# A change to a kernel

A Trainium2 kernel in Tile. Each change is traced through the code before it is run; then its result is given, and at the end why.

## The inputs

From the reference program:

~~~python
D_MODEL = 1024
BATCH = 1
SEQ = 1024
DEPTH = 1
GRID_W = 64
D_MIX = D_MODEL
EPS = 1e-6
CONV_W = 256
CONV_K = 3
NA_HEADS = 4
NA_DH = 64
NA_W = NA_HEADS * NA_DH
NA_KH = 8
NA_KW = 16
GDN_HEADS = 4
GDN_DK = 128
GDN_DV = 128
GDN_W = GDN_HEADS * GDN_DV
GDN_CONV_K = 3
GDN_CHUNK = 64
GDN_QKV = 2 * GDN_HEADS * GDN_DK + GDN_W
IN_SPLITS = (CONV_W, CONV_W, CONV_W, NA_W, NA_W, NA_W, GDN_QKV, GDN_W, 2 * GDN_HEADS, 2 * GDN_HEADS)
D_IN = 3 * CONV_W + 3 * NA_W + GDN_QKV + GDN_W + 4 * GDN_HEADS
N_GROUPS = 4
EXPERTS_PER_GROUP = 8
N_EXPERTS = N_GROUPS * EXPERTS_PER_GROUP
TOP_K = 2
D_EXPERT = 512
MOE_BLOCK = 256
kernel_name = "hybrid_parallel_conv_na_gdn_hmoe_encoder"
~~~

The reference program's inputs, by name, type and shape:

~~~text
x: float32 [1, 1024, 1024]
c: float32 [1, 1024]
norm_mix_w: float32 [1, 1024]
norm_ffn_w: float32 [1, 1024]
w_ada: float32 [1, 1024, 6144]
b_ada: float32 [1, 6144]
w_in: float32 [1, 1024, 3600]
conv_a_w: float32 [1, 3, 256]
na_rpb: float32 [1, 4, 15, 31]
gdn_conv_w: float32 [1, 3, 1536]
gdn_a_log: float32 [1, 2, 4]
gdn_dt_bias: float32 [1, 2, 4]
gdn_norm_w: float32 [1, 128]
w_out: float32 [1, 1024, 1024]
router_group_w: float32 [1, 1024, 4]
router_group_b: float32 [1, 4]
router_expert_w: float32 [1, 1024, 32]
router_expert_b: float32 [1, 32]
expert_w1: float32 [1, 32, 1024, 512]
expert_w3: float32 [1, 32, 1024, 512]
expert_w2: float32 [1, 32, 512, 1024]
final_norm_w: float32 [1024]
~~~

## The kernel

This version passes the check below. Parts that the changes do not touch are left out, as marked.

~~~python
from contextlib import ExitStack
import numpy as np
import concourse.bass as bass
import concourse.tile as tile
from concourse import mybir
F32 = mybir.dt.float32
F32R = mybir.dt.float32r
I32 = mybir.dt.int32
AF = mybir.ActivationFunctionType
OP = mybir.AluOpType
AX = mybir.AxisListType
PSUM = bass.MemoryType.PSUM
P = 128
T = 1024
# ... lines 15 to 30 left out
def _body(ctx, tc, nc, I, O):
    pe, act, dve, pool, sp = nc.tensor, nc.scalar, nc.vector, nc.gpsimd, nc.sync
# ... lines 33 to 43 left out
    M = {n: ident if not i else masks[:, i - 1] if i < 4 else emasks[:, i - 4] for i, n in enumerate(MASKS)}
# ... lines 45 to 47 left out
    def split(hi, lo, src):
        return act.copy(hi, src), dve.tensor_sub(lo, src, hi.bitcast(F32))
    half = const.tile([P, 8], F32, name="half")
    dve.memset(half, -0.5)
    dram = ctx.enter_context(tc.tile_pool(name="dram", bufs=1, space=bass.MemoryType.DRAM))
    def rsqrt_col(dst, src, scale, eps):
        n = src.shape[-1]
        t = small.tile([P, n], F32, name=f"rs{n}", tag=f"rs{n}")
        dve.tensor_scalar(t, src, scale, eps, op0=OP.mult, op1=OP.add)
# ... lines 57 to 75 left out
    qkv_d = dram.tile([12, P, T], F32, name="qkv_d")
# ... lines 77 to 98 left out
    def rounds(*threads, until=None):
        live = list(threads)
        left = list(threads if until is None else until)
        while left:
            for g in list(live):
                if next(g, live) is live:
# ... lines 105 to 111 left out
    def fast(g, n):
        for i, _ in enumerate(g):
# ... lines 114 to 128 left out
    def wload(kind, i, q=sp):
        src = win[kind][i]
        _, nk, n = src.shape
        w = wview(F32, "wr", nk, n)
        q.dma_start(w.rearrange("p k n -> p (k n)"), src.rearrange("p k n -> p (k n)"))
# ... lines 134 to 170 left out
    def x_turn(t, xn, xnT):
        for h in range(2):
# ... lines 173 to 175 left out
            act.copy(xnT[:, 4 * h:4 * h + 4, t % 4 * P:(t % 4 + 1) * P], pt)
# ... lines 177 to 193 left out
    for i in range(2):
        acc = st.tile([P, D], F32, name=f"acc{i}")
        for k in range(KT):
# ... lines 197 to 201 left out
            if i == 0 and k == 2:
                sp.dma_start(iota, I["iota"].to_broadcast([P, P]))
# ... lines 204 to 248 left out
    def tick():
        for g in list(behind):
            if next(g, behind) is behind:
# ... lines 252 to 301 left out
    def tok_first(ws, evac):
        n_ = ws[0][0].shape[-1]
        for ts in ((0, 1, 2), (3,), (4, 5, 6), (7,)):
            pss = [psm.tile([P, 512], F32, name="mm") for t in ts]
            for k in range(KT):
                wh, wl = ws[k // 4]
                for t, ps in zip(ts, pss):
                    for i, (a, b) in enumerate(((hl, wh), (hh, wl), (hh, wh))):
# ... lines 310 to 313 left out
    def zero_fill():
# ... lines 315 to 317 left out
        for c in range(NT):
            sp.dma_start(t_d[c].rearrange("a (p i f) -> (a p) i f", i=8, f=129), zt[:, None, :].to_broadcast([P, 8, 129]))
            yield
    def late_rows():
# ... lines 322 to 332 left out
        for n, (i, h, k, dst, nm) in enumerate(todo):
            c = slice(h * 512, (h + 1) * 512)
# ... lines 335 to 362 left out
    def gates():
        yield from _gates(nc, tc, I, lt, psl, M, ga_sb, par, asc, ones, g_d, ga_d, gb_d, cols, totc)
        for a in range(2):
            p = slice(64 * a, 64 * a + 64)
# ... lines 367 to 369 left out
    def evac_v(t, ps):
        act.copy(v_sb[:, t], ps[:, :256])
        dve.tensor_copy(ga_sb[:, t], ps[:, 256:272])
    def evac_q(hp, h, ps):
        c = slice(h * 512, (h + 1) * 512)
        for j in range(2):
            src = ps[64 * j:64 * j + 64]
            q = qs[2 * hp + j]
            act.activation(q[0:64, c], src, AF.Copy, scale=0.125)
            dve.scalar_tensor_tensor(q[64:128, c], src, 0.125, q[0:64, c].bitcast(F32),
                                     op0=OP.mult, op1=OP.subtract)
    def evac_k(hp, h, ps):
        c = slice(h * 512, (h + 1) * 512)
        for j in range(2):
            src = ps[64 * j:64 * j + 64]
            ka, kb = k1[2 * hp + j], k2[2 * hp + j]
            act.copy(ka[0:64, c], src)
            act.copy(ka[64:128, c], src)
            dve.tensor_sub(kb[0:64, c], src, ka[0:64, c].bitcast(F32))
            dve.tensor_sub(kb[64:128, c], src, ka[0:64, c].bitcast(F32))
    held = {}
# ... lines 391 to 399 left out
    def evac_gq(i, h, ps):
        x = padded(i) if h == 0 else held["x"]
        act.copy(x[:, 1 + h * 512:1 + (h + 1) * 512], ps)
        if h == 1:
# ... lines 404 to 408 left out
            sp.dma_start(qkv_d[i], t1)
    def evac_cc(m, h, ps):
        if h == 0:
            held["cc"] = gx.tile([P, T], F32, name="t1")
        act.copy(held["cc"][:, h * 512:(h + 1) * 512], ps)
# ... lines 414 to 418 left out
    def evac_cb(m, h, ps):
        c = slice(h * 512, (h + 1) * 512)
# ... lines 421 to 453 left out
    def na_scores(hp, b, j, bias, nb, psn):
        inner = 2 <= b <= 5
        nk = 576 if inner else 512
        kn = nk // 2
# ... lines 458 to 460 left out
        for g in range(2):
            kc = slice(rs * 64 + g * kn, rs * 64 + (g + 1) * kn)
            pe.matmul(s[:, g, :kn], qs[h][:, b * P:(b + 1) * P], k1[h][:, kc], start=True, stop=False)
            pe.matmul(s[:, g, :kn], qs[h][:, b * P:(b + 1) * P], k2[h][:, kc], start=False, stop=True)
        pv = nb.tile([P, 576], F32, name="pr")[:, :nk]
        nm = small.tile([P, 1], F32, name="nm")
        dve.tensor_tensor_reduce(out=pv.rearrange("p (a b) -> p a b", a=2), in0=s[:, :, :kn],
# ... lines 468 to 476 left out
    def na_thread(hp, nb, psn):
# ... lines 478 to 481 left out
        for it in todo + [None]:
# ... lines 483 to 487 left out
                cur = it, na_scores(hp, b, j, bias[j], nb, psn)
            yield
            if prev:
                (hp, b, j), (pv, nk, rs) = prev
                nch = (nk + P - 1) // P
                if j == 0:
                    po = psn.tile([P, 2, P], F32, name="po")
                pT = nb.tile([P, 5, P], F32, name="pT")
                pt = psn.tile([P, 4, P], F32, name="pt")
                for c in range(4):
                    pe.transpose(pt[:, c], pv[:, c * P:(c + 1) * P], ident)
                act.copy(pT[:, 0:4], pt)
                if nch == 5:
                    pe.transpose(po[:64, 1], pv[:, 512:576], ident)
                    act.copy(pT[:64, 4], po[:64, 1])
                yield
                for c in range(nch):
                    w = min(P, nk - c * P)
                    pe.matmul(po[64 * j:64 * j + 64, 0], v_sb[:w, rs // 2 + c, (2 * hp + j) * 64:(2 * hp + j + 1) * 64],
                              pT[:w, c], start=c == 0, stop=c == nch - 1)
                if j == 1:
                    yo = nb.tile([P, P], F32, name="yo")
                    act.copy(yo, po[:, 0])
                    sp.dma_start(yc_d[2 + hp, :, b * P:(b + 1) * P], yo)
            prev = cur
            yield
        na_done.append(hp)
    na_ready = []
    def begin(hp):
        def f(ws):
            while len(na_done) < hp:
                yield
            operands()
        return [], f
    def ready(hp):
        def f(ws):
            na_ready.append(hp)
            yield
        return [], f
    def p1():
        gq = [proj_feat(1536 + P * i, evac_gq, i) for i in range(12)]
        return proj(*(g for hp in range(2) for g in (begin(hp), *qk[hp], ready(hp), *gq[6 * hp:6 * hp + 6])))
    nb = nctx.enter_context(tc.tile_pool(name="nb", bufs=2, side="right"))
    psn = nctx.enter_context(tc.tile_pool(name="psn", bufs=1, space=PSUM, side="right"))
    behind += [gates(), zero_fill(), late_rows()]
    rounds(chain(p1(), every=2), chain(na_thread(0, nb, psn), na_thread(1, nb, psn)))
    while behind:
        tick()
    lctx.close()
    nctx.close()
    actx = ctx.enter_context(ExitStack())
    qctx = ctx.enter_context(ExitStack())
    g1p = qctx.enter_context(tc.tile_pool(name="g1p", bufs=1, side="right"))
    gq = qctx.enter_context(tc.tile_pool(name="gq", bufs=2, side="right"))
    psg = qctx.enter_context(tc.tile_pool(name="psg", bufs=2, space=PSUM, side="right"))
    gc = actx.enter_context(tc.tile_pool(name="gc", bufs=2))
    psc = actx.enter_context(tc.tile_pool(name="psc", bufs=3, space=PSUM))
    H4 = [P, 4, P]
    colv = cols.rearrange("p q (d h c) -> p q d h c", d=2, h=4)
    c2v = cc2.rearrange("p (u c) a -> p u c a", c=NT)
    gav, gbv = (x.rearrange("(u s) j -> u (s j)", s=16) for x in (ga_d, gb_d))
    def m4(n):
        return M[n][:, None, :].to_broadcast(H4)
    def b4(ap):
        return ap[:, :, None].to_broadcast(H4)
    def tr4(src, ps):
        p_ = ps.tile(H4, F32, name="g")
        for h in range(4):
            pe.transpose(p_[:, h], src[:, h], ident)
        return p_
    def mm4(lhsT, rhs, ps):
        p_ = ps.tile(H4, F32, name="g")
        for h in range(4):
            pe.matmul(p_[:, h], lhsT[:, h], rhs[:, h], start=True, stop=True)
        return p_
    def dense(ap):
        return bass.AP(tensor=ap.tensor, offset=ap.offset, ap=[[P, P], [HS, 4], [1, P]])
    def blocks(ap):
        return bass.AP(tensor=ap.tensor, offset=ap.offset, ap=[[16 * P + 16, 32], [P, 16], [1, 16]])
    def flat(t):
# ... lines 568 to 589 stand in the diff
        for h in range(4):
# ... lines 591 to 597 stand in the diff
        pq = tr4(f[:, 0:4], psg)
        for h in range(4):
            act.activation(sq, pq[:, h], AF.Square, accum_out=ssq[:, c, h:h + 1])
        yield
        vt = gq.tile(H4, F32, name="vt", bufs=1)
# ... lines 603 to 612 stand in the diff
        yield True
        X, L = R[:, 4:8], R[:, 0:4]
        dve.copy_predicated(L, ui4, X)
        dve.tensor_mul(L, mm4(kT, kT, psg), L)
        for h in range(4):
            dve.tensor_scalar_mul(X[:, h], L[:, h], colv[:, 1, 1, h, c:c + 1])
            dve.tensor_scalar_mul(L[:, h], L[:, h], colv[:, 1, 0, h, c:c + 1])
        dve.copy_predicated(L, ui4, X)
        sp.dma_start(dense(l_d[c, 0]), L)
        yield
        LT = R[:, 4:8]
        act.copy(LT, tr4(L, psg))
# ... lines 625 to 639 stand in the diff
        N = g1p.tile([P, 2, 16, 16], F32, name="N")
        for i, c in enumerate(cs):
            for a in range(2):
                sp.dma_start(N[32 * i:32 * i + 32, a], blocks(l_d[c, a]))
        W = g1p.tile([P, 2, 16, 16], F32, name="W")
        pool.memset(W, 0.0)
        Wf = W.rearrange("p a i j -> p a (i j)")
        pool.memset(Wf[:, :, 0:256:17], 1.0)
        pr = g1p.tile([P, 2, 15, 15], F32, name="prod")
        for i in range(1, 16):
            dve.tensor_tensor(pr[:, :, :i, :i], N[:, :, i, None, :i].to_broadcast([P, 2, i, i]),
                              W[:, :, :i, :i].rearrange("p a j c -> p a c j"), op=OP.mult)
            dve.tensor_reduce(W[:, :, i, :i], pr[:, :, :i, :i], axis=AX.X, op=OP.add)
            if i % 2:
                yield
        pool.memset(Wf[:, 1, 0:256:17], 0.0)
        Z = g1p.tile([P, 2, 16, 16], F32, name="Z")
        pool.tensor_add(Z[:, 0], W[:, 0], W[:, 1].rearrange("p i j -> p j i"))
        pool.tensor_add(Z[:, 1], W[:, 1], W[:, 0].rearrange("p i j -> p j i"))
        for i, c in enumerate(cs):
            for a in range(2):
                sp.dma_start(blocks(t_d[c, a]), Z[32 * i:32 * i + 32, a])
        done_b.update(cs)
        yield
    def prep_c(c):
        while c not in done_b:
            yield
        LT = gc.tile(H4, F32, name="LT")
        sp.dma_start(LT, dense(l_d[c, 1]))
        TT = gc.tile([P, 2, 4, P], F32, name="TT")
        for a in range(2):
            sp.dma_start(TT[:, a], dense(t_d[c, a]))
        yield
        for s in (16, 32, 64):
            BT = gc.tile(H4, F32, name="BT")
            D1 = gc.tile(H4, F32, name="D1")
            D2 = gc.tile(H4, F32, name="D2")
            pool.tensor_mul(BT, LT, m4(f"b{s}"))
            dve.tensor_mul(D1, TT[:, 0], m4(f"m{s}"))
            pool.tensor_mul(D2, TT[:, 1], m4(f"m{s}"))
            yield
            Y = gc.tile(H4, F32, name="Y")
            act.copy(Y, mm4(BT, D1, psc))
            yield
            if s < 64:
                dve.tensor_add(TT[:, 0], mm4(D2, Y, psc), TT[:, 0])
# ... lines 686 to 706 stand in the diff
    C = P
    mo = ctx.enter_context(tc.tile_pool(name="mo", bufs=1, side="right"))
    run = mo.tile([P, E], F32, name="run")
    dve.memset(run, 0.0)
    tab = mo.tile([P, 2, E], F32, name="tab")
    dve.memset(tab, 0.0)
    pos = mo.tile([P, 2, NT], F32, name="pos")
    eid = mo.tile([P, NT, 2], F32, name="eid")
    slot = mo.tile([P, NT, 2, 2], F32, name="slot")
    ix = mo.tile([P, E], I32, name="ix")
    nov = mo.tile([P, E], F32, name="nov")
    oend = mo.tile([P, E], F32, name="oend")
    novi = mo.tile([1, 1], I32, name="novi")
    bt = mo.tile([P, 1], F32, name="bt")
    oacc = mo.tile([P, NT, 4, P], F32, name="oacc")
    rows4 = oacc.rearrange("p (i t) h q -> p i (t h q)", i=4)
    g2row = rows4[:, 3]
    vctx = ctx.enter_context(ExitStack())
    vp = vctx.enter_context(tc.tile_pool(name="vp", bufs=1, side="right"))
    psr = vctx.enter_context(tc.tile_pool(name="psr", bufs=2, space=PSUM, side="right"))
    S = [None, None]
    at = [-1, -1]
    def visits(d):
        for s in range(NT):
            c = s if d == 0 else 7 - s
            while c not in done_c:
                yield
            u = lambda h: (d * 4 + h) * NT + c
            wd = []
            for i, n in ((4, "v"), (d, "t"), (3, "k"), (2, "m")):
                w = vp.tile(H4, F32, name=f"w{n}{d}")
                sp.dma_start(flat(w), w_d[c, i])
                wd.append(w)
            wv, wt, wk, wm = wd
            pool.tensor_mul(wm, wm, m4("li" if d else "ui"))
            if s:
                kT = vp.tile(H4, F32, name=f"k{d}")
                sp.dma_start(flat(kT), kn_d[c])
                qT = vp.tile(H4, F32, name=f"q{d}")
                sp.dma_start(qT, qkv_d[0:4, :, c * P:(c + 1) * P].rearrange("i p t -> p i t"))
                pk = mm4(kT, S[d], psr)
                for h in range(4):
                    dve.scalar_tensor_tensor(wv[:, h], pk[:, h], cols[:, 5, u(h):u(h) + 1], wv[:, h],
                                             op0=OP.mult, op1=OP.add)
                yield
                pq = mm4(qT, S[d], psr)
                o = oacc[:, c]
                for h in range(4):
                    qc = cols[:, 3, u(h):u(h) + 1]
                    if s < 4:
                        act.activation(o[:, h], pq[:, h], AF.Copy, scale=qc)
                    else:
                        dve.scalar_tensor_tensor(o[:, h], pq[:, h], qc, o[:, h], op0=OP.mult, op1=OP.add)
                yield
            vn = vp.tile(H4, F32, name=f"vn{d}")
            pv = mm4(wt, wv, psr)
            act.copy(vn, pv)
            if s < NT - 1:
                vd = vp.tile(H4, F32, name=f"vd{d}")
                dve.tensor_mul(vd, pv, b4(colv[:, 4, d, :, c]))
                yield
                pd = mm4(wk, vd, psr)
                if s == 0:
                    S[d] = vp.tile(H4, F32, name=f"S{d}")
                    act.copy(S[d], pd)
                else:
                    for h in range(4):
                        dve.scalar_tensor_tensor(S[d][:, h], S[d][:, h], totc[:, u(h):u(h) + 1], pd[:, h],
                                                 op0=OP.mult, op1=OP.add)
                yield
            pa = mm4(wm, vn, psr)
            if s == 0:
                act.copy(oacc[:, c], pa)
            else:
                dve.tensor_add(oacc[:, c], pa, oacc[:, c])
            at[d] = s
            yield
    vis = [visits(0), visits(1)]
    g1row = wp.tile([P, D], F32, name="g1row", bufs=1)
    sp.dma_start(g1row, g1_d.to_broadcast([P, D]))
# ... lines 787 to 806 left out
    dump("qkv", qkv_d)
# ... lines 808 to 821 left out
    sp.dma_start(gnw, I["gdn_nw"].to_broadcast([P, P]))
# ... lines 823 to 827 left out
    def row_loads():
        act.dma_start(a2row, a2_d.to_broadcast([P, D]))
        act.dma_start(b2row, b2_d.to_broadcast([P, D]))
        act.dma_start(rw, I["router_w"].rearrange("(k p) n -> p k n", p=P))
        act.dma_start(rb, I["router_b"].to_broadcast([P, 36]))
    def mixed(xt, k0, yh, yl, h):
        cs = slice(h * 512, (h + 1) * 512)
# ... lines 835 to 841 left out
        dve.tensor_add(xt[:, cs], po, xt[:, cs])
# ... lines 843 to 849 left out
    def route(c, i, lg, wq):
        def r(name, n=1, own=True):
            return wq.tile([P, n], F32, name=f"{name}{i}") if own else wqs.tile([P, n], F32, name=name)
        def first(w, src, mx, rev):
            m = r("m")
            dve.scalar_tensor_tensor(w, src, mx, rev, op0=OP.is_equal, op1=OP.mult)
# ... lines 856 to 866 left out
        dve.scalar_tensor_tensor(em.rearrange(g8, g=4), gw_[:, :, None].to_broadcast([P, 4, 8]), -1e30,
# ... lines 868 to 913 left out
    def first_half():
        for i, c in enumerate(order):
            tk = slice(c * P, (c + 1) * P)
            yc = fp.tile(H4, F32, name="fc", bufs=FB)
            sp.dma_start(yc, yc_d[:, :, tk].rearrange("k p t -> p k t"))
            xt = x2[c] = rc.tile([P, D], F32, name="x2", bufs=5)
            sp.dma_start(xt, I["x"][tk])
            yh, yl = (fp.tile(H4, F32R, name=n, bufs=FB) for n in ("fh", "fl"))
            cp = act.copy(yh, yc)
# ... lines 923 to 945 left out
    def second_half(c, i, wq):
        tk = slice(c * P, (c + 1) * P)
        z = wq.tile(H4, F32, name=f"z{i}")
        sp.dma_start(flat(z), z_d[c])
        pool.tensor_mul(z, z, gnw[:, None, :].to_broadcast(H4))
        while c not in started or min(at) < max(c, 7 - c):
            yield
        sq = wq.tile([P, P], F32, name=f"h{i}")
# ... lines 954 to 967 left out
        yh, yl = (wq.tile(H4, F32R, name=f"{n}{i}") for n in ("yh", "yl"))
# ... lines 969 to 972 left out
        for h in range(2):
            cs = slice(h * 512, (h + 1) * 512)
# ... lines 975 to 977 left out
            sp.dma_start(x2_d[tk, cs], xt[:, cs])
            act.activation(flat(z), xt[:, cs], AF.Square, accum_out=ss[:, h:h + 1])
# ... lines 980 to 982 left out
    def norm_route(c, i, wq):
        tk = slice(c * P, (c + 1) * P)
# ... lines 985 to 989 left out
        for h in range(2):
            cs = slice(h * 512, (h + 1) * 512)
            dve.scalar_tensor_tensor(xn[:, cs], xt[:, cs], rs, a2row[:, cs], op0=OP.mult, op1=OP.mult)
            (dve if c in order[-2:] else pool).tensor_add(xn[:, cs], xn[:, cs], b2row[:, cs])
        sp.dma_start(xn_d[tk], xn)
# ... lines 995 to 997 left out
        for g in range(2):
            pt = (psh or psw).tile(H4, F32, name="ht", bufs=2 if psh else 1)
            for j in range(4):
                pe.transpose(pt[:, j], xn[:, (4 * g + j) * P:(4 * g + j + 1) * P], ident)
            hT.append(wq.tile(H4, F32, name=f"hT{g}{i}"))
            act.copy(hT[g], pt)
            yield
        pl = psw.tile(H4, F32, name="ht")
# ... lines 1006 to 1011 left out
        if "x2" in O:
            sp.dma_start(O["lg"][:, c], lg)
            sp.dma_start(O["x2"][tk], xt)
            sp.dma_start(O["hf"][tk], xn)
# ... lines 1016 to 1029 left out
    def load_tile(src, q=sp):
        w = big_tile()
        flying.append(q.dma_start(w.rearrange("p k n -> p (k n)"), src).ins)
# ... lines 1033 to 1035 left out
    def load(src, q=sp):
        loaded.append(load_tile(src, q))
# ... lines 1038 to 1062 left out
    def prefetch():
# ... lines 1064 to 1075 left out
        sp.dma_start(g2row, g2_d.to_broadcast([P, D]))
    def together(*gs):
        live = list(gs)
        while live:
            for g in list(live):
                if next(g, live) is live:
# ... lines 1082 to 1119 left out
    def by_size():
# ... lines 1121 to 1131 left out
        act.copy(tabT, tt)
# ... lines 1133 to 1144 left out
        pe.matmul(ps[:, :E], ie.to_broadcast([E, P]), pm, start=True, stop=True)
# ... lines 1146 to 1159 left out
        pe.matmul(ps[:, :E], kc.to_broadcast([E, P]), ident[:E, :E], start=True, stop=True)
# ... lines 1161 to 1186 left out
    class Block:
# ... lines 1188 to 1211 left out
        def gated(self, n):
            if self.both:
                self.hc = ex.tile([P, KT, P], F32, name="xl").rearrange("p (i k) f -> p i k f", i=2)
                for i in range(2):
                    act.copy(self.hc[:, i].rearrange("p k f -> p (k f)"), self.hs[i])
# ... lines 1217 to 1242 left out
        def y(self, w, g):
            if g == 0 and self.yo is None:
# ... lines 1245 to 1261 left out
    def out_on_chip(b, weights, yo, hot, x2t):
        ys = []
        for g in range(2):
            b.y(weights(), g)
            yh, yl = (ex.tile([P, 512], F32R, name=n, tag="xh xl".split()[i]) for i, n in enumerate(("yh", "yl")))
# ... lines 1267 to 1276 left out
    def slots_of(ebs, ob):
# ... lines 1278 to 1282 left out
        for i, eb in enumerate(ebs):
            dve.tensor_scalar(on, eid, eb, None, op0=OP.is_equal)
            dve.tensor_mul(sl[:, :, :, i], slot, on[:, :, :, None].to_broadcast([P, NT, 2, 2]))
# ... lines 1286 to 1318 left out
    for p in range(E):
        places_.append([])
        for i, o in enumerate(range(0, room_of(p), C)):
# ... lines 1322 to 1332 left out
    def hidden(bs, weights, between=iter(())):
# ... lines 1334 to 1343 left out
        for n, b in enumerate(bs):
# ... lines 1345 to 1370 left out
    for p, bs in enumerate(places_):
# ... lines 1372 to 1376 left out
        if p == E - 2:
# ... lines 1378 to 1380 left out
            for i, b in enumerate(pair):
                b.yo = pyo[64 * i:64 * i + b.n]
        if p == E - 1:
            x2t = [big_tile() for _ in range(4)]
            fnw = big_tile().rearrange("p k n -> p (k n)")[:, :D]
            sp.dma_start(fnw, I["final_w"].to_broadcast([P, D]))
            hots = big_tile(F32R)
            for i, b in enumerate(pair):
# ... lines 1389 to 1398 left out
        for n, b in enumerate(bs):
            b.t(n)
    for i, xt in enumerate(x2t):
# ... lines 1402 to 1426 left out
    with tc.For_i(0, nv):
        sp.dma_start(g2row, g2_d.to_broadcast([P, D]))
# ... lines 1429 to 1444 left out
def _gates(nc, tc, I, gp, ps, M, ga_sb, par, asc, ones, g_d, ga_d, gb_d, cols, totc):
    pe, act, dve, pool, sp = nc.tensor, nc.scalar, nc.vector, nc.gpsimd, nc.sync
# ... lines 1447 to 1450 left out
    for t0 in range(0, NT, 4):
# ... lines 1452 to 1454 left out
        act.copy(gT[:, t0 * P:(t0 + 4) * P].rearrange("p (a b) -> p a b", a=4), pt)
# ... lines 1456 to 1517 left out
    cs = gp.tile([P, 4, 16], F32, name="cs")
    gv = g.rearrange("p (b j) -> p b j", j=16)
    f, r = slice(0, 64), slice(64, 128)
    dve.tensor_copy(cs[f, :, 0:1], gv[f, :, 0:1])
    dve.tensor_copy(cs[r, :, 15:16], gv[r, :, 15:16])
    for j in range(1, 16):
        if j % 5 == 0:
            yield
        dve.tensor_add(cs[f, :, j:j + 1], cs[f, :, j - 1:j], gv[f, :, j:j + 1])
        i = 15 - j
        dve.tensor_add(cs[r, :, i:i + 1], cs[r, :, i + 1:i + 2], gv[r, :, i:i + 1])
    yield
    off = gp.tile([P, 4], F32, name="off")
    dve.tensor_copy(off[f, 1:2], cs[f, 0, 15:16])
    dve.tensor_copy(off[r, 2:3], cs[r, 3, 0:1])
    for j in (1, 2):
        dve.tensor_add(off[f, j + 1:j + 2], off[f, j:j + 1], cs[f, j, 15:16])
        dve.tensor_add(off[r, 2 - j:3 - j], off[r, 3 - j:4 - j], cs[r, 3 - j, 0:1])
    Gv = G.rearrange("p (b j) -> p b j", j=16)
    dve.tensor_copy(Gv[f, 0], cs[f, 0])
    dve.tensor_copy(Gv[r, 3], cs[r, 3])
    for j in range(1, 4):
        dve.tensor_scalar(Gv[f, j], cs[f, j], off[f, j:j + 1], None, op0=OP.add)
        dve.tensor_scalar(Gv[r, 3 - j], cs[r, 3 - j], off[r, 3 - j:4 - j], None, op0=OP.add)
# ... lines 1542 to 1582 left out
    pe.matmul(tb, tot.to_broadcast([P, P]), M["ident"].rearrange("p (u a) -> p u a", a=2)[:, :, 0],
# ... lines 1584 to 1602 left out
def prep(i):
# ... lines 1604 to 1630 left out
    for i, n in enumerate(("expert_w1", "expert_w3")):
# ... lines 1632 to 1662 left out
    I = {k: nc.dram_tensor(k, v.shape, mybir.dt.from_np(v.dtype), kind="ExternalInput").ap()
         for k, v in arrays.items()}
# ... lines 1665 to 1669 left out
~~~

## The check

Each version is built for the chip and then run in the instruction-level simulator with its race detector on. The run must end, and the outputs must be finite and agree with the reference within bounds. A version can fail by a data race, a semaphore race, a deadlock, NaN or inf, wrong values, a read of memory that it has not written, or a refusal by the build. The simulator fills memory that was never written with NaN and refuses most reads of bytes that still belong to an earlier tile. Tile gives a tile its slot at its first write; tiles of one tag take their slots in the order in which the code first writes them, while other ready work may be reordered; a deadlock over slots is found when the kernel is built.

## Change 1, to the kernel above

~~~diff
--- before.py
+++ after.py
@@ -568,22 +568,20 @@
         return t.rearrange("p h t -> p (h t)")
     ui4 = M["ui"].bitcast(I32)[:, None, :].to_broadcast(H4)
     done_a, done_b, done_c = set(), set(), set()
-    def prep_load(c, d):
-        tk = slice(c * P, (c + 1) * P)
+    def prep_rows(c, d):
         f = gq.tile([P, 12, P], F32, name=f"f{d}", bufs=1)
-        sp.dma_start(f, qkv_d[:, :, tk].rearrange("i p t -> p i t"))
-        R = gq.tile([P, 8, P], F32, name=f"R{d}")
+        sp.dma_start(f, qkv_d[:, :, c * P:(c + 1) * P].rearrange("i p t -> p i t"))
+        return f
+    def prep_gates(c, d):
+        R = gq.tile([P, 8, P], F32, name=f"R{d}", bufs=1)
         for a, src in ((0, gav), (1, gbv)):
-            sp.dma_start(R[64 * a:64 * a + 64], src[:, tk][None].to_broadcast([64, 8, P]))
-        return f, R
+            sp.dma_start(R[64 * a:64 * a + 64], src[:, c * P:(c + 1) * P][None].to_broadcast([64, 8, P]))
+        return R
     def prep_a(c, f, R):
         Rv = R.rearrange("p u (a j) -> p u a j", a=2)
         dve.tensor_tensor(Rv, Rv, c2v[:, :, c, :, None].to_broadcast([P, 8, 2, 64]), op=OP.subtract)
         act.activation(R, R, AF.Abs)
         act.activation(R, R, AF.Exp, scale=-1.0)
-        m = gq.tile(H4, F32, name="m")
-        act.copy(m, R[:, 4:8])
-        dve.copy_predicated(m, ui4, R[:, 0:4])
         sq = gq.tile([P, P], F32, name="sq", bufs=1)
         pk = tr4(f[:, 4:8], psg)
         ssk = small.tile([P, 4], F32, name="ssk")
@@ -591,7 +589,7 @@
             act.activation(sq, pk[:, h], AF.Square, accum_out=ssk[:, h:h + 1])
         rk = small.tile([P, 4], F32, name="rk")
         rsqrt_col(rk, ssk, 1.0, EPS)
-        kn = gq.tile(H4, F32, name="kn")
+        kn = gq.tile(H4, F32, name="kn", bufs=3)
         dve.tensor_mul(kn, pk, b4(rk))
         sp.dma_start(w_d[c, 3], flat(kn))
         yield
@@ -603,10 +601,13 @@
         act.copy(vt, tr4(f[:, 8:12], psg))
         sp.dma_start(w_d[c, 4], flat(vt))
         yield
-        kT = gq.tile(H4, F32, name="kT")
+        kT = gq.tile(H4, F32, name="kT", bufs=3)
         act.copy(kT, tr4(kn, psg))
         sp.dma_start(kn_d[c], flat(kT))
         yield
+        m = gq.tile(H4, F32, name="m", bufs=1)
+        act.copy(m, R[:, 4:8])
+        dve.copy_predicated(m, ui4, R[:, 0:4])
         pkq = mm4(kT, f[:, 0:4], psg)
         dve.tensor_mul(m, pkq, m)
         sp.dma_start(w_d[c, 2], flat(m))
@@ -625,15 +626,16 @@
         sp.dma_start(dense(l_d[c, 1]), LT)
         done_a.add(c)
         yield
-    def prep_as(cs):
-        d = cs[0] // 7
-        nxt = prep_load(cs[0], d)
+    def prep_as(d, cs):
+        f, R = prep_rows(cs[0], d), prep_gates(cs[0], d)
         for i, c in enumerate(cs):
-            f, R = nxt
+            nxt = None
             for n in prep_a(c, f, R):
                 if n and i + 1 < len(cs):
-                    nxt = prep_load(cs[i + 1], d)
+                    nxt = prep_rows(cs[i + 1], d)
                 yield
+            if nxt is not None:
+                f, R = nxt, prep_gates(cs[i + 1], d)
     def prep_b(cs):
         while not done_a.issuperset(cs):
             yield
@@ -686,21 +688,20 @@
             dve.tensor_add(TT[:, 1], mm4(Y, D2, psc), TT[:, 1])
             yield
         for d, n in ((0, "ui"), (1, "li"))[::1 if c < 4 else -1]:
-            to = gc.tile(H4, F32, name="to")
+            to = gc.tile(H4, F32, name="to", bufs=1)
             for h in range(4):
                 dve.scalar_tensor_tensor(to[:, h], TT[:, 1, h], colv[:, 2, d, h, c:c + 1], M[n], op0=OP.mult, op1=OP.mult)
             sp.dma_start(w_d[c, d], flat(to))
         done_c.add(c)
         yield
     halves = (0, 7, 1, 6, 2, 5, 3, 4)
-    lo, up = (0, 1, 2, 3), (7, 6, 5, 4)
     conv = [g for m in range(2) for g in (proj_feat(256 + P * m, evac_cc, m), proj_feat(512 + P * m, evac_cx, m),
                                           proj_feat(P * m, evac_cb, m))]
     zs = [proj_tok(g, evac_z(g)) for g in range(2)]
     inverses = chain(prep_b((0, 7, 1, 6)), prep_b((2, 5, 3, 4)))
     prj = proj(*conv, *zs, q=act)
     pcs = [chain(*(prep_c(c) for c in halves[i::2])) for i in range(2)]
-    pas = [prep_as(lo), prep_as(up)]
+    pas = [prep_as(d, cs) for d, cs in enumerate(((0, 6, 3), (7, 2, 4), (1, 5)))]
     rounds(*pas, prj, *pcs, inverses, until=[*pas, inverses])
     qctx.close()
     E = 32
~~~

### Trace

1. Hunks in order.
 - Hunk 1: `prep_load` is split into `prep_rows` (tag `f{d}`, one buffer) and `prep_gates` (tag `R{d}`, two buffers down to one). The three `m` lines leave the top of `prep_a`.
 - Hunk 2: tag `kn` goes from the pool's two buffers to three.
 - Hunk 3: tag `kT` goes to three. `m` becomes one buffer and is filled just before `pkq`.
 - Hunk 4: `prep_as(d, cs)` loads rows at the `yield True` point and gates after `prep_a` ends.
 - Hunk 5: `to` goes to one buffer, `lo, up` are removed, and `pas` becomes three threads over (0,6,3), (7,2,4), (1,5).

2. Space. A tile `f` is 12·128·4 = 6144 B per partition, `R` is 4096, and `kn`, `kT`, `m`, `to` are 2048 each. `f` goes from two tiles to three (+6144). `R` goes from four to three (−4096). `kn` and `kT` add 2048 each; `m` and `to` drop 2048 each. The net growth is 2048 B. The full total cannot be formed from the printed lines, so this is left as small growth.

3. Do `f` reads survive the earlier reload? `prep_rows(cs[i + 1], d)` runs when `n` is True, that is at `yield True`. The reads of `f` are `tr4(f[:, 4:8], psg)`, `tr4(f[:, 0:4], psg)`, `tr4(f[:, 8:12], psg)` and `mm4(kT, f[:, 0:4], psg)`, all written before that yield. The reload therefore waits only on work already written. For the last chunk `i + 1 < len(cs)` is false and `nxt` stays None, so `if nxt is not None` skips.

4. Does `R` with one buffer hold? Its last accessor is `sp.dma_start(dense(l_d[c, 1]), LT)` with `LT = R[:, 4:8]`, followed by `done_a.add(c)` and a yield. `prep_gates` runs only once `prep_a` is exhausted, so the next `R` follows every access of the old one in its thread, and `R0`, `R1`, `R2` are separate tags.

5. Is `m` given the same values at its new place? It copies `R[:, 4:8]` and takes `R[:, 0:4]` under `ui4` after the Abs and Exp. `R` is overwritten only from `dve.copy_predicated(L, ui4, X)`, after `yield True`. Nothing between changes it. The span from `act.copy(m, ...)` to `sp.dma_start(w_d[c, 2], flat(m))` has no yield, so no other thread's `m` falls inside; one buffer is enough.

6. `kn` lives from step one to `tr4(kn, psg)`, and `kT` from there to `mm4(kT, kT, psg)`, both across yields. With threads in turn the allocation order is 0,7,1,6,2,5,3,4. The fourth `kn` (chunk 6) needs chunk 0's slot, which thread 0 has finished with in code order. The seventh (chunk 3) needs that of chunk 6, same thread. Three buffers match three threads.

7. Which tiles kept their count although a third thread was added? `sq = gq.tile([P, P], F32, name="sq", bufs=1)` is unchanged, and so is `psg` with `bufs=2`. `sq` is written by `act.activation(sq, pk[:, h], AF.Square, ...)` before the first yield, and again by `act.activation(sq, pq[:, h], AF.Square, ...)` after it. One `sq` tile therefore lives across a yield, and its release waits for the second group of writes.

8. The order of the code. `rounds(*pas, prj, ...)` advances every live thread once per pass (`for g in list(live): if next(g, live) is live`). Pass one: thread 0 runs `prep_a(0)` to its first yield, then thread 1 does chunk 7, then thread 2 chunk 1. Pass two resumes thread 0 at `pq = tr4(f[:, 0:4], psg)`. In `psg`, tag `g`, the first writes come in the order pk(0), pk(7), pk(1), pq(0). Each is 4·128·4 = 2048 B, one bank, and there are two slots. `prep_c` uses `psc`, so no other printed thread adds to this tag.

9. The before version by the same count, with two threads: the order is pk(0), pk(7), pq(0). pk(0) is squared into sq(0), multiplied into `kn`, and released. pk(7) waits in the second slot, because sq(7) needs the single `sq` slot. pq(0) takes the slot pk(0) left, its Square finishes sq(0), and sq(7) may start. That closes for two threads.

10. With three threads: pk(0) takes slot A, pk(7) slot B. sq(0) is written, `kn`(0) is made, and A is freed. Next in tag order is pk(1), which takes A. It needs only `f2` and `ident`, so it has no reason to wait.
 - pq(0) now needs A or B.
 - B is held by pk(7), whose reader is the Square into sq(7).
 - A is held by pk(1), whose reader is the Square into sq(1).
 - sq(7) needs the one `sq` slot, held by sq(0) until the Square of pq(0).
 - sq(1) comes after sq(7) in its tag.
 - The Square of pq(0) needs pq(0) in PSUM.
 
 The ring is pq(0) → pk(7) → sq(7) → sq(0) → pq(0), with pk(1) closing the other slot.

11. Can reordering avoid the ring? pq(0) could escape only by being written ahead of pk(1), but tiles of one tag are first written in code order. `dve.tensor_mul(kn, pk, b4(rk))` for chunk 7 cannot come early either, since `rk` derives from `ssk`, which the Squares into sq(7) produce through `accum_out`. No schedule opens it.

12. Remaining places. `prep_b((0, 7, 1, 6))` waits for chunks that come first or second in their threads, and `(2, 5, 3, 4)` are all covered, so that wait in the generators ends. `to` is filled and stored without a yield between. `lo` and `up` have no printed use left; lines left out cannot be judged.

13. Weighing. The row, gate, `m`, `kn` and `kT` changes hold. The third thread makes two `psg` slots and one `sq` slot wait on each other in the first two passes, on every schedule. The forecast is a slot deadlock found when the kernel is built, ahead of any value being computed.

Verdict before the run: it deadlocks (chance of passing: 5 in 100).

### Result

The version deadlocked.

~~~text
DeadlockException: Deadlock detected!
Tile W_4131 (needed by I-4132, InstMemset from kernel.py::647) is waiting for a slot of tag 'W' (without tag= or offset=, a tile's tag is its name) of pool 'g1p' (bufs=1); all of that tag's slots are held by W_3833.
Tile m_3401 (needed by I-3402, InstTensorCopy from kernel.py::609) is waiting for a slot of tag 'm' (without tag= or offset=, a tile's tag is its name) of pool 'gq' (bufs=1); all of that tag's slots are held by m_3389.
Tile sq_3233 (needed by I-3240, InstActivation from kernel.py::589) is waiting for a slot of tag 'sq' (without tag= or offset=, a tile's tag is its name) of pool 'gq' (bufs=1); all of that tag's slots are held by sq_3207.
Tile g_3294 (needed by I-3295, InstMatmult from kernel.py::556) is waiting for a slot of tag 'g' (without tag= or offset=, a tile's tag is its name) of pool 'psg' (bufs=2); all of that tag's slots are held by g_3234, g_3260.
Tile f0_3399 (needed by I-3400, InstDMACopy from kernel.py::573) is waiting for a slot of tag 'f0' (without tag= or offset=, a tile's tag is its name) of pool 'gq' (bufs=1); all of that tag's slots are held by f0_3199.
Tile f1_3411 (needed by I-3412, InstDMACopy from kernel.py::573) is waiting for a slot of tag 'f1' (without tag= or offset=, a tile's tag is its name) of pool 'gq' (bufs=1); all of that tag's slots are held by f1_3225.
Tile f2_3423 (needed by I-3424, InstDMACopy from kernel.py::573) is waiting for a slot of tag 'f2' (without tag= or offset=, a tile's tag is its name) of pool 'gq' (bufs=1); all of that tag's slots are held by f2_3251.
Tile R0_3516 (needed by I-3517, InstDMACopy from kernel.py::578) is waiting for a slot of tag 'R0' (without tag= or offset=, a tile's tag is its name) of pool 'gq' (bufs=1); all of that tag's slots are held by R0_3201.
[cut]
~~~

## Trying a fix

Step 10 found this ring: `sq_3233` (chunk 7) waits for `sq_3207` (chunk 0), whose last Squares need `g_3294`, while `g_3234` and `g_3260` hold `psg`. The third thread sets it off. A repair must end `sq`'s life before the yield; a second scratch tile does so without space.

~~~diff
--- before.py
+++ after.py
@@ -594,4 +594,5 @@
         sp.dma_start(w_d[c, 3], flat(kn))
         yield
+        sq = gq.tile([P, P], F32, name="sq", bufs=1)
         pq = tr4(f[:, 0:4], psg)
         for h in range(4):
~~~

Each `sq` tile is now finished within one step, so chunk 7's Squares need only chunk 0's first group, and `g_3234` and `g_3260` drain before `pq`. In code order, `m`, `vt`, `f`, `R` and every `psg` tile also free in time; `kn` and `kT` peak at three. No byte is added. The remaining risk is the change's own 2048 B growth or a fault in left-out lines. Chance of passing: 88 in 100.

The patched version passed the check.

The run confirms that three threads pass the check, with the buffer counts of the change unchanged; the patched version was not run on a chip. The patch cures the fault: each `sq` tile ends in its own step. It adds no buffer and takes back no line of the change. With one scratch slot, chunk 0's second Squares now follow the first Squares of chunks 7 and 1. No run tested a hunk alone. The word "must" in the try is too strong: by step 10, a second `sq` slot would also break this ring, since chunk 7's Squares could then start and free its `psg` slot; no run tried that.

## Why change 1 failed

The deciding rule is from the check: tiles of one tag are first written in the order of the code. The other half is that a slot stays held by its tile until that tile's last use; the message names the tiles that still hold the slots. The earlier kernel, with the same `sq` and `psg` counts, was protected by having two threads: chunk 0's second group was then the third `g` and took the slot that its first group had left.

On a chip. The build stops while the instructions are being ordered, so no program exists and nothing reaches a chip.

The trace in hindsight. Steps 8, 10 and 11 decided it and hold: they give the order of the `g` tiles, the ring, and the reason that reordering does not open it. Step 7 had already named the tile that lives across a yield. Step 2's sum recounts to 6144 − 4096 + 2048 + 2048 − 2048 − 2048 = 2048 B, and the patched version, with the same buffers, was built with that growth. It keeps the three threads, the single-buffered `R`, `m` and `to`, the three `kn` and `kT` buffers and the moved `m` lines, so steps 3 to 6 agree with a passing run, though no run took them one by one. Step 12 said that lines left out could not be judged for `lo` and `up`; the patched version passes without them.

To carry over. When another interleaved generator thread is added, count every shared tag whose tile lives across a yield, the PSUM tag feeding it included, and list first writes pass by pass; here `kn` and `kT` were raised to three while `sq` stayed at one and `psg` at two. A scratch tile need not live across the yield at all: a new tile of the same tag after it needs no further slot.
